# A change to a kernel

A Trainium2 kernel in Tile. Each change is traced through the code before it is run; then its result is given, and at the end why.

## The inputs

From the reference program:

~~~python
D_MODEL = 1024
BATCH = 1
SEQ = 2048
DEPTH = 1
CHUNK = 64
MIX_WIDTH = D_MODEL
POOL_WIDTH = MIX_WIDTH // 2
POOL_WINDOWS = (2, 4, 8, 16)
POOL_GROUPS = len(POOL_WINDOWS)
POOL_GROUP_DIM = POOL_WIDTH // POOL_GROUPS
DN_WIDTH = MIX_WIDTH - POOL_WIDTH
DN_HEADS = 4
DN_HEAD_DIM = DN_WIDTH // DN_HEADS
CONV_K = 4
IN_COLS = POOL_WIDTH + 4 * DN_WIDTH + 2 * DN_HEADS
MEM_LEN = 256
XA_HEADS = 4
XA_HEAD_DIM = D_MODEL // XA_HEADS
D_FF = 4 * D_MODEL
EPS = 1e-6
kernel_name = "hymba_pool_gdn_memxattn_layer"
_drawn_inputs = setup_inputs
def setup_inputs(seed: int = 0) -> dict:
    key = jax.random.key(seed)
    ks = jax.random.split(key, 24)
    def nrm(k, shape, scale):
        return jax.random.normal(k, shape, jnp.float32) * scale
    def gain(k, shape):
        return 1.0 + 0.05 * jax.random.normal(k, shape, jnp.float32)
    L = DEPTH
    return {
        "x": nrm(ks[0], (BATCH, SEQ, D_MODEL), 1.0),
        "mem": nrm(ks[1], (BATCH, MEM_LEN, D_MODEL), 1.0),
        "norm_mix_g": gain(ks[2], (L, D_MODEL)),
        "w_in": nrm(ks[3], (L, D_MODEL, IN_COLS), D_MODEL ** -0.5),
        "w_pool": nrm(ks[4], (L, POOL_GROUPS, POOL_GROUP_DIM, POOL_GROUP_DIM), POOL_GROUP_DIM ** -0.5),
        "pool_scale": gain(ks[5], (L, POOL_WIDTH)),
        "conv_w": nrm(ks[6], (L, CONV_K, 3 * DN_WIDTH), CONV_K ** -0.5),
        "a_log": jnp.log(jax.random.uniform(ks[7], (L, DN_HEADS), jnp.float32, 1.0, 16.0)),
        "dt_bias": 0.5 + 0.1 * jax.random.normal(ks[8], (L, DN_HEADS), jnp.float32),
        "dn_out_norm_g": gain(ks[9], (L, DN_HEAD_DIM)),
        "w_out": nrm(ks[10], (L, MIX_WIDTH, D_MODEL), MIX_WIDTH ** -0.5),
        "norm_xattn_g": gain(ks[11], (L, D_MODEL)),
        "mem_norm_g": gain(ks[12], (L, D_MODEL)),
        "w_xq": nrm(ks[13], (L, D_MODEL, D_MODEL), D_MODEL ** -0.5),
        "w_xk": nrm(ks[14], (L, D_MODEL, D_MODEL), D_MODEL ** -0.5),
        "w_xv": nrm(ks[15], (L, D_MODEL, D_MODEL), D_MODEL ** -0.5),
        "w_xo": nrm(ks[16], (L, D_MODEL, D_MODEL), D_MODEL ** -0.5),
        "norm_mlp_g": gain(ks[17], (L, D_MODEL)),
        "w_up": nrm(ks[18], (L, D_MODEL, D_FF), D_MODEL ** -0.5),
        "w_down": nrm(ks[19], (L, D_FF, D_MODEL), D_FF ** -0.5),
        "final_norm_g": gain(ks[20], (D_MODEL,)),
    }
def setup_inputs(seed=0):
    import zlib
    import numpy as np
    out = dict(_drawn_inputs(seed))
    spreads = {}
    factors = {'dt_bias': 8.0,
     'dn_out_norm_g': 3.243,
     'norm_xattn_g': 8.0,
     'mem_norm_g': 8.0,
     'norm_mlp_g': 6.526}
    for name, (base, spread) in spreads.items():
        noise = np.random.default_rng([zlib.crc32(name.encode()), seed]).standard_normal(out[name].shape)
        drawn = base * np.exp(spread * noise) if base else spread * noise
        out[name] = __import__('jax').numpy.asarray(drawn.astype(out[name].dtype))
    for name, factor in factors.items():
        out[name] = (out[name] * factor).astype(out[name].dtype)
    return out
~~~

## The kernel

This version passes the check below. Parts that the changes do not touch are left out, as marked.

~~~python
from contextlib import ExitStack
import concourse.bass as bass
import concourse.tile as tile
from concourse import bass_utils, mybir
from concourse.masks import make_identity
from concourse._compat import with_exitstack
F32 = mybir.dt.float32
F32R = mybir.dt.float32r
BF16 = mybir.dt.bfloat16
AF = mybir.ActivationFunctionType
ALU = mybir.AluOpType
P = 128
S = 2048
D = 1024
DFF = 4096
MEM = 256
H = 4
TB = 512
NB = S // TB
NT = TB // P
KC = D // P
EPS = 1e-6
WINDOWS = (2, 4, 8, 16)
C_U, C_Q, C_K, C_V, C_Z = 0, 512, 1024, 1536, 2048
SW = 1056
G1, K1, K2, Q1, V1, HN, VO, TS, ND, PD = 3, 3, 2, 4, 5, (17, 17, 17, 16), 4, 0, 3, 1
@with_exitstack
def hymba_layer(ctx: ExitStack, tc: tile.TileContext, x, mem, norm_mix_g, w_in, w_pool, pool_scale, conv_w,
# ... lines 29 to 35 left out
    wp = ctx.enter_context(tc.tile_pool(name="wp", bufs=3))
    sm = ctx.enter_context(tc.tile_pool(name="sm", bufs=2))
    dram = ctx.enter_context(tc.tile_pool(name="dram", bufs=1, space=bass.MemoryType.DRAM))
    ps_acc = ctx.enter_context(tc.tile_pool(name="ps_acc", bufs=4, space=bass.MemoryType.PSUM))
    ps_tr = ctx.enter_context(tc.tile_pool(name="ps_tr", bufs=2, space=bass.MemoryType.PSUM))
    ps_dl = ctx.enter_context(tc.tile_pool(name="ps_dl", bufs=2, space=bass.MemoryType.PSUM))
    yT_d = [dram.tile([D, TB], F32, tag=f"yT_d{i}", name=f"yT_d{i}") for i in range(NB)]
    wop_d = dram.tile([TB, D], F32, tag="wop_d", name="wop_d")
    wqk_d = dram.tile([D, D], F32, tag="wqk_d", name="wqk_d")
    vwo_d = dram.tile([D, D], F32, tag="vwo_d", name="vwo_d")
    kTm_d = dram.tile([D, MEM], F32, tag="kTm_d", name="kTm_d")
    vTm_d = dram.tile([D, MEM], F32, tag="vTm_d", name="vTm_d")
    NS = NB // 2
# ... lines 49 to 55 stand in the diff
    def acc_tile(nm):
        return ps_acc.tile([P, 512], F32, tag="acc", name=nm)
    def tr_tile(nm):
        return ps_tr.tile([P, 512], F32, tag="tr", name=nm)
    def dl_tile(nm):
        return ps_dl.tile([P, 512], F32, tag="dl", name=nm)
    ident = const.tile([P, P], F32, tag="ident", name="ident")
    make_identity(nc, ident)
    ones = const.tile([P, P], F32, tag="ones", name="ones")
    nc.vector.memset(ones, 1.0)
    mhalf = const.tile([P, 16], F32, tag="mhalf", name="mhalf")
    nc.vector.memset(mhalf, -0.5)
    def wsplit(src, a, n, nm):
        raw = wp.tile([P, SW], F32, tag="w32", name=f"ws_{nm}")[:, :a * n]
        nc.sync.dma_start(raw.rearrange("p (a n) -> p a n", a=a), src)
        hi = wp.tile([P, SW], F32R, tag="whi", name=f"wh_{nm}")[:, :a * n]
        lo = wp.tile([P, SW], F32R, tag="wlo", name=f"wl_{nm}")[:, :a * n]
        split_ps(hi, lo, raw)
        return hi.rearrange("p (a n) -> p a n", a=a), lo.rearrange("p (a n) -> p a n", a=a)
    def split_ps(hi, lo, ps, gain=None):
        if gain is None:
            nc.scalar.copy(hi, ps)
            nc.vector.tensor_tensor(lo, ps, hi.bitcast(F32), ALU.subtract)
        else:
            nc.scalar.activation(hi, ps, AF.Copy, scale=gain)
            nc.vector.scalar_tensor_tensor(lo, ps, gain, hi.bitcast(F32), ALU.mult, ALU.subtract)
    def mm3(ps, lh, ll, rh, rl, first, last):
        nc.tensor.matmul(ps, lhsT=lh, rhs=rh, start=first, stop=False)
        nc.tensor.matmul(ps, lhsT=lh, rhs=rl, start=False, stop=False)
        nc.tensor.matmul(ps, lhsT=ll, rhs=rh, start=False, stop=last)
    def powmh(dst, src, add):
        nc.scalar.activation(dst, src, AF.Copy, bias=add)
        nc.gpsimd.tensor_tensor(dst, dst, mhalf[:, :dst.shape[-1]], ALU.pow)
    def rms_scale(dst, src, nm):
        ss = sm.tile([P, 1], F32, tag="ss", name=f"ss_{nm}", bufs=4)
        nc.scalar.activation(dst, src, AF.Square, scale=1.0 / 32, accum_out=ss)
        rs = sm.tile([P, 1], F32, tag="rs", name=f"rs_{nm}", bufs=4)
        powmh(rs, ss, EPS)
        return rs
# ... lines 95 to 99 left out
    cvp = rctx.enter_context(tc.tile_pool(name="cvp", bufs=2, side="right"))
    def quad(w, kh, nh):
        return w[kh * TB:(kh + 1) * TB, nh * TB:(nh + 1) * TB]
    def y_mat(key):
        if key in ("s", "v"):
            return wqk_d if key == "s" else vwo_d
        i = int(key[1])
        return n3_d[i] if key[0] == "n" else w_down[i * D:(i + 1) * D, :]
    def y_half(key, kh):
        if key == "o":
            return wop_d if kh == 0 else w_out[TB:D, :]
# ... lines 111 to 117 stand in the diff
        def fetch(u):
            c, h = units[u]
            t_ = alloc(f"cb_{key}_{u}")
            v = t_.rearrange("p (b a n) -> p b a n", b=2, a=2)
# ... lines 122 to 132 stand in the diff
            v = t_.rearrange("p (j n) -> p j n", j=4)
            y11, y12, y21, y22 = v[:, 0], v[:, 1], v[:, 2], v[:, 3]
            eng.tensor_tensor(y11, y12, y11, ALU.subtract)
            eng.tensor_tensor(y12, y22, y12, ALU.subtract)
            eng.tensor_tensor(y22, y22, y11, ALU.subtract)
            eng.tensor_tensor(y21, y21, y22, ALU.subtract)
            nc.gpsimd.dma_start(place(sums_d[key]), v)
            yield
    with ExitStack() as actx:
        dp = actx.enter_context(tc.tile_pool(name="dp", bufs=1))
        d2 = actx.enter_context(tc.tile_pool(name="d2", bufs=2))
        sma = actx.enter_context(tc.tile_pool(name="sma", bufs=2))
        def transposed_operand(src_tiles, ntok, gain, nm):
            res = []
            per = 512 // ntok
            for d0 in range(0, KC, per):
                hi = hp.tile([P, 512], F32R, tag="hhi", name=f"hhi_{nm}_{d0}")
                lo = hp.tile([P, 512], F32R, tag="hlo", name=f"hlo_{nm}_{d0}")
                for dd in range(per):
                    d = d0 + dd
                    pt = tr_tile(f"ptr_{nm}_{d}")
                    for t, st in enumerate(src_tiles):
                        nc.tensor.transpose(pt[:, t * P:(t + 1) * P], st[:, d * P:(d + 1) * P], ident)
                    sl = slice(dd * ntok, (dd + 1) * ntok)
                    split_ps(hi[:, sl], lo[:, sl], pt[:, :ntok], gain[:, d:d + 1])
                    res.append((hi[:, sl], lo[:, sl]))
# ... lines 159 to 166 left out
        def dense(gen):
# ... lines 168 to 174 left out
        def x_load(b):
            bk = Blk()
            bk.xts = []
            for t in range(NT):
                xt = xp.tile([P, D], F32, tag="xt", name=f"xt_{b}_{t}")
                nc.sync.dma_start(xt, x[b * TB + t * P:b * TB + (t + 1) * P, :])
                jk = d2.tile([P, D], BF16, tag="jk", name=f"jk_{b}_{t}", bufs=1)
                rs = rms_scale(jk, xt, f"x{b}_{t}")
                nc.vector.tensor_scalar_mul(xt, xt, rs)
                bk.xts.append(xt)
# ... lines 185 to 195 left out
        nc.gpsimd.affine_select(out=inc4, in_=inc4, pattern=[[0, H], [1, P]], base=0, channel_multiplier=-1,
                                compare_op=ALU.is_ge, fill=0.0)
        gt = dp.tile([P, P], F32, tag="gt", name="gt")
        nc.gpsimd.memset(gt, 1.0)
        nc.gpsimd.affine_select(out=gt, in_=gt, pattern=[[-1, P]], base=-1, channel_multiplier=1,
                                compare_op=ALU.is_ge, fill=0.0)
# ... lines 202 to 238 left out
        def proj_tm(b, bk, c0, n, done):
# ... lines 240 to 243 left out
            for t in range(NT):
# ... lines 245 to 249 left out
                done(t, ps)
                yield
        def proj_cm(b, bk, c0, done):
            for cc in range(0, 512, 256):
                ws = [wsplit(w_in_v[:, 4 * i:4 * i + 4, c0 + cc:c0 + cc + 256], 4, 256, f"in{b}_{c0 + cc}_{i}")
                      for i in range(2)]
                for c in range(2):
# ... lines 257 to 263 left out
                    done(cc // P + c, ps)
                    yield
        def gates(b, bk):
            ba = bk.ba
            bb, aa = ba[:, :, 0:4], ba[:, :, 4:8]
            nc.vector.tensor_tensor(aa, aa, dtb.unsqueeze(1).broadcast_to([P, NT, H]), ALU.add)
            ab = sma.tile([P, NT, 8], F32, tag="ab", name=f"ab_{b}")
            nc.vector.scalar_tensor_tensor(ab, ba, -1.0, ba, ALU.mult, ALU.max)
# ... lines 272 to 277 left out
            nc.vector.reciprocal(den, den)
            beta = sma.tile([P, NT, H], F32, tag="beta", name=f"beta_{b}")
            nc.vector.tensor_tensor(beta, mnb, den, ALU.mult)
            nc.scalar.activation(ab, ab, AF.Ln, bias=1.0)
            gg = sma.tile([P, NT, H], F32, tag="gg", name=f"gg_{b}")
            nc.vector.scalar_tensor_tensor(gg, aa, 0.0, ab[:, :, 4:8], ALU.max, ALU.add)
            nc.vector.tensor_tensor(gg, gg, nega.unsqueeze(1).broadcast_to([P, NT, H]), ALU.mult)
            lnb = sma.tile([P, NT, H], F32, tag="lnb", name=f"lnb_{b}")
            nc.vector.scalar_tensor_tensor(lnb, bb, 0.0, ab[:, :, 0:4], ALU.min, ALU.subtract)
            bk.at = at = [dp.tile([P, H, P], F32, tag=f"at{t}", name=f"at{t}_{b}") for t in range(NT)]
            gs = [sma.tile([P, NT, H], F32R, tag=f"gs{i}", name=f"gs{i}_{b}", bufs=1) for i in range(2)]
            nc.scalar.copy(gs[0], gg)
            nc.vector.tensor_tensor(gs[1], gg, gs[0].bitcast(F32), ALU.subtract)
            def masked(t):
                res = []
                for i, tag in enumerate(("gm", "hx")):
                    m_ = d2.tile([P, H, P], F32R, tag=tag, name=f"gm{i}_{b}_{t}")
                    nc.gpsimd.tensor_tensor(m_, inc4, gs[i].bitcast(F32)[:, t, :].unsqueeze(2).broadcast_to([P, H, P]),
                                            ALU.mult)
                    res.append(m_)
# ... lines 298 to 311 left out
            nc.vector.tensor_tensor(bk.kds, tail, beta, ALU.mult)
            bk.gates = True
            for t in range(NT):
# ... lines 315 to 317 left out
                if t + 2 < NT:
                    ms_.append(masked(t + 2))
                for h in range(H):
                    nc.scalar.activation(at[t][:, h, :], pd[:, h * P:(h + 1) * P], AF.Exp, bias=lnb[:, t, h:h + 1])
                nc.gpsimd.tensor_tensor(at[t], at[t], inc4, ALU.mult)
                yield
            bk.decay = True
        def conv_silu(b, ps, ch, dst):
            raw = cvp.tile([P, 527], F32, tag="raw", name=f"raw_{b}_{ch}")
            nc.gpsimd.tensor_copy(raw[:, 0:3], halo[:, ch, :])
            nc.scalar.copy(raw[:, 3:515], ps)
            if b < NB - 1:
                nc.gpsimd.tensor_copy(halo[:, ch, :], raw[:, 512:515])
            ac = cvp.tile([P, 527], F32, tag="cac", name=f"cac_{b}_{ch}")
            a5 = ac[:, :512]
            nc.vector.tensor_scalar_mul(a5, raw[:, 0:512], g_cv[:, 0, ch:ch + 1])
            for j in range(1, 4):
                nc.vector.scalar_tensor_tensor(a5, raw[:, j:j + 512], g_cv[:, j, ch:ch + 1], a5, ALU.mult, ALU.add)
# ... lines 336 to 341 left out
        def sumsq(pt, nm):
            ss = sma.tile([P, NT], F32, tag="sq4", name=f"sq4_{nm}", bufs=6)
            for t in range(NT):
                jk = d2.tile([P, P], BF16, tag="jq", name=f"jq_{nm}_{t}")
                nc.scalar.activation(jk, pt[:, t * P:(t + 1) * P], AF.Square, accum_out=ss[:, t:t + 1])
            return ss
        def k_head(b, bk, h, ps):
# ... lines 349 to 352 left out
            ss = sumsq(pt, f"k{b}_{h}")
            rk = sma.tile([P, NT], F32, tag="rk", name=f"rk_{b}_{h}", bufs=4)
            powmh(rk, ss, EPS)
            kd = bk.kd
            nc.vector.tensor_tensor(kd[:, h], pt.rearrange("p (t c) -> p t c", t=NT),
                                    rk.unsqueeze(2).broadcast_to([P, NT, P]), ALU.mult)
# ... lines 359 to 362 left out
            nc.scalar.copy(bk.kT[:, h, :], pk)
            bk.nk += 1
            while not hasattr(bk, "gates"):
                yield
            nc.gpsimd.tensor_tensor(kd[:, h], kd[:, h], bk.kds[:, :, h:h + 1].broadcast_to([P, NT, P]), ALU.mult)
        def q_head(b, bk, h, ps):
# ... lines 369 to 371 left out
            ss = sumsq(pt, f"q{b}_{h}")
            nc.gpsimd.tensor_scalar(bk.sq[:, :, h], ss, float(P), float(P) * EPS, ALU.mult, ALU.add)
            bk.nq += 1
        def v_head(b, bk, h, ps):
# ... lines 376 to 379 left out
            nc.scalar.copy(bk.vv[:, h], pt.rearrange("p (t c) -> p t c", t=NT))
            bk.nv += 1
        def inverse(b, bk):
            while bk.nk < H or not hasattr(bk, "decay"):
                yield
            yield
            UT = bk.UT = dp.tile([P, 16, P], F32, tag="UT", name=f"UT_{b}")
            for t in range(NT):
# ... lines 388 to 391 left out
                nc.vector.tensor_tensor(UT[:, 4 * t:4 * t + 4, :], pu.rearrange("p (h c) -> p h c", h=H), bk.at[t],
                                        ALU.mult)
            ub = dp.tile([64, 32, 32], F32, tag="ub", name=f"ub_{b}")
            dU = dram.tile([4, 16, 32, 32], F32, tag="dU", name=f"dU_{b}", bufs=2)
            for q4 in range(4):
                sl = slice(32 * q4, 32 * q4 + 32)
                nc.scalar.dma_start(dU[q4].rearrange("m r c -> r m c"), UT[sl, :, sl])
# ... lines 399 to 403 left out
            with tc.high_priority():
                for i in range(31, 0, -1):
                    w = 32 - i
                    tv = tb[:, :i * w].rearrange("p (r c) -> p r c", r=i)
                    nc.vector.tensor_tensor(tv, ub[:, 0:i, i:i + 1].broadcast_to([64, i, w]),
                                            xb[:, i:i + 1, i:32].broadcast_to([64, i, w]), ALU.mult)
                    nc.vector.tensor_tensor(xb[:, 0:i, i:32], xb[:, 0:i, i:32], tv, ALU.subtract)
            dX = dram.tile([4, 16, 32, 32], F32, tag="dX", name=f"dX_{b}", bufs=2)
            nc.scalar.dma_start(dX.rearrange("q m r c -> (q m) r c"), xb)
            for q4 in range(4):
                sl = slice(32 * q4, 32 * q4 + 32)
                nc.scalar.dma_start(Dm[sl, :, sl], dX[q4].rearrange("m r c -> r m c"))
            yield from hold(HN[b])
            threads.append(horner(b, bk, (0, 2)))
            threads.append(horner(b, bk, (1, 3)))
        def horner(b, bk, ts):
            UT = bk.UT
            for t in ts:
# ... lines 422 to 435 left out
                cur = Dm[:, m4, :]
                for it in range(3):
# ... lines 438 to 447 left out
                    cur = nx
# ... lines 449 to 462 left out
        def chain(b, bk):
            while not (hasattr(bk, "qk") and bk.nv == H):
                yield
            vv, kT, qT, kd, at, UT = bk.vv, bk.kT, bk.qT, bk.kd, bk.at, bk.UT
            for t in range(NT):
# ... lines 468 to 471 left out
                if not fst:
# ... lines 473 to 484 left out
                    nc.vector.tensor_tensor(oq, p2.rearrange("p (h c) -> p h c", h=H),
                                            bk.gam[:, t, :].unsqueeze(2).broadcast_to([P, H, P]), ALU.mult)
# ... lines 487 to 492 left out
                nc.scalar.copy(wv, p3.rearrange("p (h c) -> p h c", h=H))
                yield
                if not (b == NB - 1 and t == NT - 1):
# ... lines 496 to 501 left out
                    else:
                        for h in range(H):
                            nc.vector.scalar_tensor_tensor(Sst[:, h, :], Sst[:, h, :], bk.tot[:, t, h:h + 1],
                                                           p5[:, h * P:(h + 1) * P], ALU.mult, ALU.add)
                p4 = (dl_tile if b == NB - 1 else acc_tile)(f"p4_{b}_{t}")
                for h in range(H):
                    nc.tensor.matmul(p4[:, h * P:(h + 1) * P], lhsT=at[t][:, h, :], rhs=wv[:, h, :],
# ... lines 509 to 512 left out
                else:
                    nc.vector.tensor_tensor(ov, p4.rearrange("p (h c) -> p h c", h=H), oq, ALU.add)
                threads.append(y_tile(b, bk, t))
                yield
        def y_tile(b, bk, t):
# ... lines 518 to 524 left out
            nc.gpsimd.tensor_tensor(s2, sq[:, t, :], sq[:, t, :], ALU.mult)
            nc.gpsimd.tensor_tensor(s2, s2, ms, ALU.mult)
            nc.gpsimd.tensor_scalar(s2, s2, 1.0 / P, EPS, ALU.mult, ALU.add)
            nc.gpsimd.tensor_tensor(s2, s2, mhalf[:, :H], ALU.pow)
            nc.gpsimd.tensor_tensor(s2, s2, sq[:, t, :], ALU.mult)
            while bk.nz < NT:
                yield
            nc.gpsimd.tensor_tensor(zt[t], zt[t], s2.unsqueeze(2).broadcast_to([P, H, P]), ALU.mult)
            nc.vector.tensor_tensor(zt[t], zt[t], ov, ALU.mult)
# ... lines 534 to 540 left out
            nc.scalar.dma_start(yT_d[b][TB:D, t * P:(t + 1) * P].rearrange("(h p) s -> p h s", p=P), yst)
        def pool_group(b, g, ps):
            w = WINDOWS[g]
            raw = cvp.tile([P, 527], F32, tag="raw", name=f"rawu_{b}_{g}")
            nc.gpsimd.tensor_copy(raw[:, 0:15], uhalo[:, g, :])
            nc.scalar.copy(raw[:, 15:527], ps)
            if b < NB - 1:
                nc.gpsimd.tensor_copy(uhalo[:, g, :], raw[:, 512:527])
            cur, sh, off = raw, 1, 0
            while sh < w:
                nxt = cvp.tile([P, 527], F32, tag="cac" if sh in (1, 4) else "sT", name=f"pl_{b}_{g}_{sh}")
                off += sh
                nc.gpsimd.tensor_tensor(nxt[:, off:527], cur[:, off:527], cur[:, off - sh:527 - sh], ALU.add)
                cur, sh = nxt, sh * 2
            po = cvp.tile([P, 527], F32, tag="cac", name=f"po_{b}_{g}")
            nc.vector.scalar_tensor_tensor(po[:, 0:512], cur[:, 15:527], 1.0 / w, raw[:, 15:527],
                                           ALU.mult, ALU.subtract)
            if b == 0:
                nc.vector.tensor_tensor(po[:, 0:w], cur[:, 15:15 + w], invc[:, 0:w], ALU.mult)
                nc.vector.tensor_tensor(po[:, 0:w], po[:, 0:w], raw[:, 15:15 + w], ALU.subtract)
# ... lines 561 to 565 left out
        def w_pool_out():
# ... lines 567 to 574 left out
            nxt = transposed(0)
            yield
            for g in range(4):
                wpT = nxt
                if g < 3:
                    nxt = transposed(g + 1)
                for hf in range(2):
                    wo = ht(f"wo_{g}_{hf}")
                    nc.sync.dma_start(wo, w_out[g * P:(g + 1) * P, hf * 512:(hf + 1) * 512])
                    wn = ht(f"wn_{g}_{hf}")
                    pw = acc_tile(f"pw_{g}_{hf}")
                    nc.tensor.matmul(pw, lhsT=wpT, rhs=wo, start=True, stop=True)
                    nc.scalar.copy(wn, pw)
                    nc.scalar.dma_start(wop_d[g * P:(g + 1) * P, hf * 512:(hf + 1) * 512], wn)
                yield
        def mem_proj(wsrc, dst, nm):
            mts = []
            for t in range(2):
                ss = sma.tile([P, 2], F32, tag="ss2", name=f"ss2_{nm}_{t}")
                halves = []
                for i in range(2):
# ... lines 596 to 598 left out
                    nc.scalar.activation(jk, mt, AF.Square, scale=1.0 / 32, accum_out=ss[:, i:i + 1])
                    halves.append(mt)
                rs = sma.tile([P, 1], F32, tag="rs", name=f"rsm_{nm}_{t}", bufs=4)
                nc.gpsimd.tensor_tensor(rs, ss[:, 0:1], ss[:, 1:2], ALU.add)
                powmh(rs, rs, EPS)
                for mt in halves:
                    nc.vector.tensor_scalar_mul(mt, mt, rs)
                mts.append(halves)
            yield
            mT = []
            for d0 in range(0, KC, 2):
                hi = hp.tile([P, 512], F32R, tag="hhi", name=f"mhi_{nm}_{d0}")
                lo = hp.tile([P, 512], F32R, tag="hlo", name=f"mlo_{nm}_{d0}")
                for dd in range(2):
# ... lines 613 to 617 left out
                    sl = slice(dd * MEM, (dd + 1) * MEM)
                    split_ps(hi[:, sl], lo[:, sl], pt[:, :MEM], g_mem[:, d:d + 1])
                    mT.append((hi[:, sl], lo[:, sl]))
# ... lines 621 to 623 left out
            for cc in range(0, D, 256):
                ws = [wsplit(wv_[:, 4 * i:4 * i + 4, cc:cc + 256], 4, 256, f"{nm}_{cc}_{i}") for i in range(2)]
                og = ht(f"{nm}og_{cc}")
                for c in range(2):
# ... lines 628 to 632 left out
                    nc.scalar.copy(og[:, c * MEM:(c + 1) * MEM], ps[:, :MEM])
                    yield
                nc.scalar.dma_start(dv_[:, cc // P:cc // P + 2, :], og.rearrange("p (k m) -> p k m", k=2))
        def mem_load(src, nm):
            sv = src.rearrange("(k p) m -> p k m", p=P)
            res = []
            for i in range(4):
                raw = ht(f"{nm}st_{i}")
                nc.sync.dma_start(raw.rearrange("p (k m) -> p k m", k=2), sv[:, 2 * i:2 * i + 2, :])
                hi = hp.tile([P, 512], F32R, tag="hhi", name=f"{nm}hi_{i}")
                lo = hp.tile([P, 512], F32R, tag="hlo", name=f"{nm}lo_{i}")
                split_ps(hi, lo, raw)
                res += [(hi[:, c * MEM:(c + 1) * MEM], lo[:, c * MEM:(c + 1) * MEM]) for c in range(2)]
            return res
        def mem_qk():
# ... lines 648 to 650 left out
            def prep(h):
                qs = []
                for i in range(4):
                    q_ = ht(f"wq_{h}_{i}").rearrange("p (k e) -> p k e", k=2)
                    nc.sync.dma_start(q_, wq_v[:, 2 * i:2 * i + 2, h * 256:(h + 1) * 256])
                    qs.append(q_)
                wqT = []
                for e in range(2):
                    hi = wp.tile([P, SW], F32R, tag="whi", name=f"wqh_{h}_{e}")
                    lo = wp.tile([P, SW], F32R, tag="wlo", name=f"wql_{h}_{e}")
                    for i in range(2):
# ... lines 662 to 665 left out
                        split_ps(hi[:, i * 512:(i + 1) * 512], lo[:, i * 512:(i + 1) * 512], pt)
                    wqT.append((hi, lo))
                return wqT
            for h in range(H):
                wqT = prep(h)
                yield
                for k in range(KC):
# ... lines 673 to 679 left out
                    nc.scalar.copy(og[:, k % 2, :], ps[:, :MEM])
# ... lines 681 to 684 left out
        def mem_vo():
            vTm = mem_load(vTm_d, "lv")
            for h in range(H):
                ws = [wsplit(w_xo[(2 * h + e) * P:(2 * h + e + 1) * P, :].unsqueeze(1), 1, D, f"xo_{h}_{e}")
                      for e in range(2)]
                for mc in range(2):
                    for hf in range(2):
# ... lines 692 to 698 left out
                        nc.scalar.copy(og, ps)
# ... lines 700 to 707 left out
        def sums_out():
            for c in range(4):
                ys = [ht(f"so_{c}_{i}") for i in range(4)]
                for i, y_ in enumerate(ys):
                    nc.sync.dma_start(y_, y_quad("o", i // 2, i % 2)[c * P:(c + 1) * P, :])
                y11, y12, y21, y22 = ys
                nc.gpsimd.tensor_tensor(y11, y12, y11, ALU.subtract)
                nc.gpsimd.tensor_tensor(y12, y22, y12, ALU.subtract)
                nc.gpsimd.tensor_tensor(y22, y22, y11, ALU.subtract)
                nc.gpsimd.tensor_tensor(y21, y21, y22, ALU.subtract)
                for i, y_ in enumerate(ys):
                    nc.gpsimd.dma_start(sums_d["o"][i, c // 2, :, c % 2 * TB:(c % 2 + 1) * TB], y_)
                yield
        for b in range(NB):
            bk = nxt_blk
            bk.nk = bk.nq = bk.nv = bk.nz = 0
            bk.T = set()
# ... lines 725 to 735 left out
            dense(proj_tm(b, bk, C_Z + 256, 264, z2_done))
            threads.append(gates(b, bk))
            bk.kT = dp.tile([P, H, TB], F32, tag="kT", name=f"kT_{b}")
            bk.kd = dp.tile([P, H, NT, P], F32, tag="kd", name=f"kd_{b}")
            dense(proj_cm(b, bk, C_K, lambda h, ps: threads.append(k_head(b, bk, h, ps))))
            threads.append(inverse(b, bk))
            bk.qT = dp.tile([P, H, TB], F32, tag="qT", name=f"qT_{b}")
            bk.sq = sma.tile([P, NT, H], F32, tag="sq", name=f"sq_{b}")
            dense(proj_cm(b, bk, C_Q, lambda h, ps: threads.append(q_head(b, bk, h, ps))))
            threads.append(qk(b, bk))
            bk.vv = dp.tile([P, H, NT, P], F32, tag="vv", name=f"vv_{b}")
            dense(proj_cm(b, bk, C_V, lambda h, ps: threads.append(v_head(b, bk, h, ps))))
            threads.append(chain(b, bk))
            dense(proj_cm(b, bk, C_U, lambda g, ps: pool_group(b, g, ps)))
            dense(proj_tm(b, bk, C_Z, 256, z1_done))
            if b + 1 < NB:
                nxt_blk = x_load(b + 1)
            if b == 0:
                dense(mem_proj(w_xk, kTm_d, "xk"))
                dense(w_pool_out())
            elif b == 1:
                dense(beside(mem_proj(w_xv, vTm_d, "xv"), sums_out()))
            elif b == 2:
                dense(mem_qk())
            else:
                while any(th.gi_code.co_name.endswith("_head") for th in threads):
                    step()
                rctx.close()
                winT = rctx.enter_context(tc.tile_pool(name="winT", bufs=2, side="right", reuse_waits="tile"))
        first = {}
        def prep_first():
            for nm in ("sh", "sl", "th", "tl"):
                first[nm] = [winT.tile([P, D], F32R, tag=nm, name=f"{nm}_f{i}") for i in range(2)]
            for c in range(4):
                for src, hi, lo in ((yT_d[0], "sh", "sl"), (wop_d, "th", "tl")):
                    raw = ht(f"rf_{hi}_{c}")
# ... lines 772 to 779 stand in the diff
            step()
        for _ in range(4):
            next(pf)
            step()
        while threads:
            step()
    hpl = ctx.enter_context(tc.tile_pool(name="hpl", bufs=8, reuse_waits="tile"))
    ap_ = ctx.enter_context(tc.tile_pool(name="ap", bufs=10, reuse_waits="tile"))
    wx = ctx.enter_context(tc.tile_pool(name="wx", bufs=2, reuse_waits="tile"))
    tr = ctx.enter_context(tc.tile_pool(name="tr", bufs=3, reuse_waits="tile"))
# ... lines 790 to 792 left out
    macros = [(kind, sb, 0) for kind in "osv" for sb in range(NS)]
    macros += [(kind, sb, g) for sb in range(NS) for g in range(DFF // D) for kind in "ud"]
# ... lines 795 to 797 left out
    def wtile(pool, tag, nm, dt=F32, **kw):
        return pool.tile([P, D], dt, tag=tag, name=nm, **kw)
    nraw = [0]
    def loads(n):
        mc, j = steps[n]
        kind, sb, g = mc
        m, nm = mac[mc], f"{n}"
        if kind != "d" and j in (1, 2):
            for q in {1: ("11", "21"), 2: ("12", "22")}[j]:
                k0, c0 = (TB if q[1] == "2" else 0), int(q[0]) - 1
                if kind == "u":
                    src = wup_v[:, k0 // P:k0 // P + 4, g * D + c0 * TB:g * D + (c0 + 1) * TB]
                else:
                    src = {"o": yT_d, "s": n1_d, "v": pT_d}[kind]
                    src = src[2 * sb + c0] if kind == "o" else src[sb][:, c0 * TB:(c0 + 1) * TB]
                    src = src[k0:k0 + TB, :].rearrange("(k p) n -> p k n", p=P)
                m[q] = []
                for i in range(2):
                    t_ = wp.tile([P, SW], F32, tag=("w32", "whi", "wlo")[nraw[0] % 3], name=f"x{q}_{nm}_{i}")[:, :D]
                    nraw[0] += 1
                    nc.sync.dma_start(t_.rearrange("p (k f) -> p k f", k=2), src[:, 2 * i:2 * i + 2, :])
                    m[q].append(t_)
        if n == 0:
            return
        key = {"u": f"n{sb}", "d": f"w{g}"}.get(kind, kind)
        T = m.setdefault("T", {})[j] = []
        for i in range(2):
            if n == 1 and i == 0:
                t_ = wp.tile([P, SW], F32, tag="wlo", name=f"t_{nm}_{i}")[:, :D]
            else:
                t_ = wtile(tr, "tr", f"t_{nm}_{i}")
            if j in (1, 2, 3):
                kh, nh = {1: (0, 0), 2: (1, 0), 3: (1, 1)}[j]
                src = y_quad(key, kh, nh)[i * 2 * P:(i + 1) * 2 * P, :]
                nc.sync.dma_start(t_.rearrange("p (k n) -> p k n", k=2), src.rearrange("(k p) n -> p k n", p=P))
            else:
                nc.sync.dma_start(t_, sums_d[key][{5: 0, 7: 1, 4: 2, 6: 3}[j], i])
            T.append(t_)
    def prep(n):
        mc, j = steps[n]
        kind, sb, g = mc
        m, nm = mac[mc], f"{n}"
        if kind == "d" and j == 1:
            up = mac["u", sb, g]
            m["11"], m["12"], m["21"], m["22"] = up["c11"], up["c21"], up["c12"], up["c22"]
# ... lines 843 to 862 stand in the diff
        mc = macros[k]
        kind = mc[0]
        m = mac[mc]
        eng = nc.vector if kind == "d" or k <= NA else nc.gpsimd
        if part == 0:
            for i in range(2):
                eng.tensor_tensor(m["21"][i], m["11"][i], m["21"][i], ALU.subtract)
        elif part == 1:
            m["N"] = [wtile(ap_, "a", f"n_{k}_{i}") if kind == "d" else wtile(wx, "wn", f"n_{k}_{i}") for i in range(2)]
            for i in range(2):
                eng.tensor_tensor(m["N"][i], m["22"][i], m["21"][i], ALU.subtract)
        elif part == 2:
            for i in range(2):
                eng.tensor_tensor(m["11"][i], m["N"][i], m["11"][i], ALU.add)
        else:
            for i in range(2):
                eng.tensor_tensor(m["12"][i], m["12"][i], m["N"][i], ALU.subtract)
    NA = 2 * 3
    cur = {}
    def rows(kind, sb):
        pool, tag = (hpl, "h") if sb == 0 or kind == "d" else (ap_, "a")
        res = [wtile(pool, tag, f"{kind}r{sb}_{t}") for t in range(8)]
        if kind != "s":
            src = x[sb * D:(sb + 1) * D, :] if kind == "o" else h_d[sb]
            for t in range(8):
                nc.sync.dma_start(res[t], src[t * P:(t + 1) * P, :])
        return res
# ... lines 890 to 896 stand in the diff
        kind, sb, g = mc
        m, nm = mac[mc], f"{n}"
        if kind == "d" and g == DFF // D - 1 and j == 1:
            m["gf"] = [prp.tile([P, TB], F32, tag="pw", name=f"gf{sb}_{i}") for i in range(2)]
            for i in range(2):
                nc.sync.dma_start(m["gf"][i], final_norm_g[i * TB:(i + 1) * TB].partition_broadcast(P))
        S, T = m["S"].pop(j), m["TT"].pop(j)
        alpha = j in (1, 6, 7, 4)
        key = "A" if alpha else "B"
        start, last = j in (1, 2, 5), j in (4, 2, 3)
        if start:
            if alpha:
                m[key] = [acc_tile(f"A{nm}_{t}") for t in range(4)]
            else:
                m[key] = [(tr_tile if t < 2 else dl_tile)(f"B{nm}_{t}") for t in range(4)]
        for t in range(4):
            ps = m[key][t]
            for c in range(4):
                sh, sl = S[c // 2]
                th, tl = T[c // 2]
                a0, b0 = c % 2 * TB + t * P, c % 2 * TB
                for i_, (l_, r_) in enumerate(((sh, th), (sh, tl), (sl, th))):
# ... lines 919 to 921 left out
            yield lambda t=t, ps=ps: {"u": evac_up, "s": evac_sc}.get(kind, evac_add)(n, j, t, ps)
    def evac_up(n, j, t, ps):
        m, nm = mac[steps[n][0]], f"{n}"
        q = {1: "c11", 2: "c11", 6: "c12", 7: "c22", 5: "c22", 4: "c21", 3: "c12"}[j]
        if t == 0 and q not in m:
            m[q] = [wtile(ap_, "a", f"{q}_{nm}_{i}") for i in range(2)]
        whole = m[q][t // 2]
        o_ = whole[:, t % 2 * TB:t % 2 * TB + TB]
        if j in (1, 6, 7):
            nc.scalar.copy(o_, ps)
# ... lines 932 to 934 left out
        else:
            nc.vector.tensor_tensor(o_, ps, o_, ALU.add)
        if t % 2 == 1:
            def rest():
                if j != 4:
                    nc.scalar.activation(whole, whole, AF.Relu)
                nc.scalar.activation(whole, whole, AF.Square)
            return rest
    PLACE = {1: (0, 0), 2: (0, 0), 6: (0, 1), 7: (4, 1), 5: (4, 1), 4: (4, 0), 3: (0, 1)}
    def evac_add(n, j, t, ps):
        (kind, sb, g), _ = steps[n]
# ... lines 946 to 952 stand in the diff
            for i, gf in enumerate(mac[kind, sb, g]["gf"]):
                hv = h_[:, i * TB:(i + 1) * TB]
                nc.vector.scalar_tensor_tensor(hv, hv, rs, gf, ALU.mult, ALU.mult)
            nc.sync.dma_start(out[sb * D + (r + t) * P:sb * D + (r + t + 1) * P, :], h_)
    def evac_sc(n, j, t, ps):
        (kind, sb, g), _ = steps[n]
        r, c0 = PLACE[j]
        pr = cur[kind, sb][r + t][:, c0 * TB:(c0 + 1) * TB]
        if j in (1, 6, 7):
            nc.scalar.copy(pr, ps)
            return
        src = ps
        if j != 4:
            nc.vector.tensor_tensor(pr, ps, pr, ALU.add)
            src = pr
        sv, pv = [v.rearrange("p (h m) -> p h m", h=2) for v in (src, pr)]
        mx = sm.tile([P, 2], F32, tag="mx", name=f"mx{n}_{t}", bufs=4)
        nc.vector.tensor_reduce(mx, sv, mybir.AxisListType.X, ALU.max)
        rs, nrs = rowsc[sb, r // 4]
        nc.vector.tensor_scalar_mul(mx, mx, nrs[:, t:t + 1])
        def rest():
            sx = sm.tile([P, 2], F32, tag="sx", name=f"sx{n}_{t}", bufs=4)
            for i in range(2):
                nc.scalar.activation(pv[:, i, :], sv[:, i, :], AF.Exp, bias=mx[:, i:i + 1], scale=rs[:, t:t + 1],
                                     accum_out=sx[:, i:i + 1])
            def scaled():
                nc.vector.reciprocal(sx, sx)
                nc.scalar.activation(pv[:, 0, :], pv[:, 0, :], AF.Copy, scale=sx[:, 0:1])
                if sb == 0:
                    nc.scalar.activation(pv[:, 1, :], pv[:, 1, :], AF.Copy, scale=sx[:, 1:2])
                else:
                    nc.vector.tensor_scalar_mul(pv[:, 1, :], pv[:, 1, :], sx[:, 1:2])
            return scaled
        return rest
    rowsc = {}
    def squares(kind, sb, half):
        hs = cur[kind, sb][4 * half:4 * half + 4]
        ss = sm.tile([P, 4], F32, tag="ss4", name=f"ss{kind}{sb}_{half}", bufs=2)
# ... lines 991 to 1001 stand in the diff
                                      for i in range(2)]
# ... lines 1003 to 1010 stand in the diff
        for half in (1, 0):
            dst = {"o": n1_d, "s": pT_d, "v": n3_d}[kind][sb][:, half * TB:(half + 1) * TB]
            src = cur[kind, sb][4 * half:4 * half + 4]
            for d0 in range(0, KC, 2):
                pts = []
                for d in (d0, d0 + 1):
                    pt = (tr_tile if d % 2 else dl_tile)(f"pt{kind}{sb}_{half}_{d}")
                    for t in range(4):
                        nc.tensor.transpose(pt[:, t * P:(t + 1) * P], src[t][:, d * P:(d + 1) * P], ident)
                    pts.append((d, pt))
                def out_(pts=pts):
                    for d, pt in pts:
                        nr = prp.tile([P, TB], F32, tag="pw", name=f"nr{kind}{sb}_{half}_{d}")
                        if d % 2 == 0:
                            if gain is None:
                                nc.scalar.copy(nr, pt)
                            else:
                                nc.scalar.activation(nr, pt, AF.Copy, scale=gain[:, d:d + 1])
                        elif gain is None:
                            nc.vector.tensor_copy(nr, pt)
                        else:
                            nc.vector.tensor_scalar_mul(nr, pt, gain[:, d:d + 1])
# ... lines 1033 to 1064 stand in the diff
        normed = side and macros[k - 1][0] != "s"
        if side and idx == 0:
            tu[k] = turned(*macros[k - 1][:2])
# ... lines 1068 to 1080 stand in the diff
                if normed and idx == 0:
# ... lines 1082 to 1117 stand in the diff
            loads(n + 2)
        if n + 1 < len(steps):
            for _ in prep(n + 1):
                pass
        if idx == 0:
            if k > NA + 1:
                open_rows(k)
            adds(k, 0)
            adds(k, 1)
        elif idx == 1:
            adds(k, 2)
            adds(k, 3)
        sum_units(k, idx)
        for ev in chains(n):
            after(after(after([ev])))
# ... lines 1133 to 1135 left out
    m0["S"] = {1: list(zip(first["sh"], first["sl"]))}
    m0["TT"] = {1: list(zip(first["th"], first["tl"]))}
    loads(2)
    open_rows(0)
    for ev in chains(0):
        after(after(after([ev])))
# ... lines 1142 to 1144 left out
    for _ in prep(1):
        pass
    adds(0, 0)
    adds(0, 1)
    E_ = mybir.EngineType
    with tc.manual_schedule(engines={E_.PE}):
        with tc.manual_schedule(engines={E_.Activation, E_.DVE, E_.Pool}):
            for n in range(1, 7 * (NA + 1)):
                step_fixed(n)
            close_fixed()
        for n in range(7 * (NA + 1), len(steps)):
# ... lines 1156 to 1159 left out
_OUTS = [((1, S, D), 'float32')]
def kernel(**inputs):
# ... lines 1162 to 1168 left out
    for name in _INS:
        a = _np.ascontiguousarray(inputs[name])
        arrays[f"in_{name}_dram"] = a
        args.append(nc.dram_tensor(f"in_{name}_dram", a.shape, _mybir.dt.from_np(a.dtype), kind="ExternalInput").ap())
    for i, (shape, dtype) in enumerate(_OUTS):
        dt = _mybir.dt.from_np(_np.dtype(dtype))
        args.append(nc.dram_tensor(f"out_{i}_dram", shape, dt, kind="ExternalOutput").ap())
# ... lines 1176 to 1180 left out
~~~

## The check

Each version is built for the chip and then run in the instruction-level simulator with its race detector on. The run must end, and the outputs must be finite and agree with the reference within bounds. A version can fail by a data race, a semaphore race, a deadlock, NaN or inf, wrong values, a read of memory that it has not written, or a refusal by the build. The simulator fills memory that was never written with NaN and refuses most reads of bytes that still belong to an earlier tile. Tile gives a tile its slot at its first write; tiles of one tag take their slots in the order in which the code first writes them, while other ready work may be reordered; a deadlock over slots is found when the kernel is built. The race detector takes semaphore waits and drains, with what follows from them, as order. Queue order serves between TensorE's matmuls and transposes, except in the row-tile case below; on another engine it does not order a compute instruction's write after an earlier compute instruction's read, whatever the distance. It also counts as data races, when nothing orders them, two engines on one PSUM bank and 32-partition quadrant, reads included; two matmuls from different row tiles of one tiling mode into one bank and quadrant; and two Pool instructions in which different Q7 cores both read or both write the same 16 partitions, the cores being counted from each operand's start partition. A wait on an engine's compute instruction covers its earlier compute instructions. Most reads of SBUF or PSUM bytes last written under another tensor's name are refused, padding included.

## Change 1, to the kernel above

~~~diff
--- before.py
+++ after.py
@@ -49,7 +49,7 @@
     h_d = [dram.tile([D, D], F32, tag=f"h_d{i}", name=f"h_d{i}") for i in range(NS)]
     n1_d, pT_d, n3_d = [[dram.tile([D, D], F32, tag=f"{nm}{i}", name=f"{nm}{i}") for i in range(NS)]
                         for nm in ("n1_d", "pT_d", "n3_d")]
-    lo_d = {key: dram.tile([7, 2, P, D], F32, tag=f"lo_{key}", name=f"lo_{key}") for key in "osv"}
+    lo_d = {key: dram.tile([7, 2, P, D], F32, tag=f"lo_{key}", name=f"lo_{key}") for key in "sv"}
     LO = {1: 0, 2: 1, 3: 2, 5: 3, 7: 4, 4: 5, 6: 6}
     sums_d = {key: dram.tile([4, 2, P, D], F32, tag=f"sums_{key}", name=f"sums_{key}")
               for key in ["o", "s", "v"] + [f"n{i}" for i in range(NS)] + [f"w{i}" for i in range(DFF // D)]}
@@ -111,7 +111,7 @@
         return y_mat(key)[kh * TB:(kh + 1) * TB, :]
     def y_quad(key, kh, nh):
         return y_half(key, kh)[:, nh * TB:(nh + 1) * TB]
-    def sums(key, alloc, eng):
+    def sums(key, alloc, eng, depth, stop):
         W = TB // 2
         src = [y_half(key, kh).rearrange("(c p) (a n) -> c p a n", p=P, a=2) for kh in range(2)]
         units = [(c, h) for c in range(4) for h in range(2)]
@@ -122,11 +122,15 @@
             for b in range(2):
                 nc.gpsimd.dma_start(v[:, b], src[b][c, :, :, h * W:(h + 1) * W])
             return t_
-        nxt = fetch(0)
+        ready = []
+        def fill(u, n, end):
+            while len(ready) < n and u + len(ready) < end:
+                ready.append(fetch(u + len(ready)))
         for u, (c, h) in enumerate(units):
-            t_ = nxt
-            if u + 1 < len(units):
-                nxt = fetch(u + 1)
+            end = len(units) if u >= stop else stop
+            fill(u, depth, end)
+            t_ = ready.pop(0)
+            fill(u + 1, depth, end)
             c0 = c % 2 * TB + h * W
             def place(dst):
                 return dst[:, c // 2, :, c0:c0 + W].rearrange("j p n -> p j n")
@@ -772,8 +776,6 @@
                     nc.sync.dma_start(raw, src[c * P:(c + 1) * P, 0:TB])
                     sl = slice(c % 2 * TB, (c % 2 + 1) * TB)
                     split_ps(first[hi][c // 2][:, sl], first[lo][c // 2][:, sl], raw)
-                if c % 2 == 1:
-                    nc.sync.dma_start(lo_d["o"][0, c // 2], first["tl"][c // 2].bitcast(F32))
                 yield
         pf = prep_first()
         for _ in mem_vo():
@@ -843,20 +845,20 @@
         raw = m[{1: "11", 2: "12", 6: "N", 7: "21", 5: "11", 4: "22", 3: "12"}[j]]
         S, T = m.setdefault("S", {}).setdefault(j, []), m.setdefault("TT", {}).setdefault(j, [])
         w_ = win[(n + 1) % 2]
-        known = kind in "osv" and sb > 0
+        known = kind in "sv" and sb > 0
         for i in range(2):
             T.append([wtile(w_, a, f"{a}_{nm}_{i}", F32R) for a in ("th", "tl")])
             if known:
                 nc.gpsimd.dma_start(T[i][1].bitcast(F32), lo_d[kind][LO[j], i])
         for i in range(2):
             S.append([wtile(w_, a, f"{a}_{nm}_{i}", F32R) for a in ("sh", "sl")])
-            split_ps(*S[i], raw[i])
+            nc.scalar.copy(S[i][0], raw[i])
+            nc.scalar.copy(T[i][0], m["T"][j][i])
             yield
-            if known:
-                nc.scalar.copy(T[i][0], m["T"][j][i])
-            else:
-                split_ps(*T[i], m["T"][j][i])
-                if kind in "osv":
+            nc.vector.tensor_tensor(S[i][1], raw[i], S[i][0].bitcast(F32), ALU.subtract)
+            if not known:
+                nc.vector.tensor_tensor(T[i][1], m["T"][j][i], T[i][0].bitcast(F32), ALU.subtract)
+                if kind in "sv":
                     nc.sync.dma_start(lo_d[kind][LO[j], i], T[i][1].bitcast(F32))
             yield
     def adds(k, part):
@@ -890,7 +892,9 @@
     def open_rows(k):
         if k < len(macros):
             kind, sb, g = macros[k]
-            if kind in "osv" or (kind == "d" and g == 0):
+            if kind == "d" and g == 0 and sb == 0:
+                cur[kind, sb] = cur["v", sb]
+            elif kind in "osv" or (kind == "d" and g == 0):
                 cur[kind, sb] = rows(kind, sb)
     def chains(n):
         mc, j = steps[n]
@@ -946,7 +950,11 @@
         r, c0 = PLACE[j]
         h_ = cur[kind, sb][r + t]
         sl = slice(c0 * TB, c0 * TB + TB)
-        nc.vector.tensor_tensor(h_[:, sl], ps, h_[:, sl], ALU.add)
+        if kind == "d":
+            nc.vector.scalar_tensor_tensor(h_[:, sl], ps, rowsc["v", sb, r // 4][:, t:t + 1], h_[:, sl],
+                                           ALU.mult, ALU.add)
+        else:
+            nc.vector.tensor_tensor(h_[:, sl], ps, h_[:, sl], ALU.add)
         if kind == "d" and g == DFF // D - 1 and j in (4, 3):
             jk = jp.tile([P, D], BF16, tag="jk", name=f"fj{sb}_{r + t}")
             rs = rms_scale(jk, h_, f"f{sb}_{r + t}")
@@ -991,11 +999,16 @@
         for t, h_ in enumerate(hs):
             jk = jp.tile([P, D], BF16, tag="jk", name=f"nj{kind}{sb}_{half}_{t}")
             nc.scalar.activation(jk, h_, AF.Square, scale=1.0 / 32, accum_out=ss[:, t:t + 1])
-            nc.sync.dma_start(h_d[sb][(4 * half + t) * P:(4 * half + t + 1) * P, :], h_)
+            if kind == "o" or sb > 0:
+                nc.sync.dma_start(h_d[sb][(4 * half + t) * P:(4 * half + t + 1) * P, :], h_)
             if t == 1:
                 yield
-        rs = sm.tile([P, 4], F32, tag="rs4", name=f"rs{kind}{sb}_{half}", bufs=2)
-        powmh(rs, ss, EPS)
+        if kind == "o":
+            rs = sm.tile([P, 4], F32, tag="rs4", name=f"rs{kind}{sb}_{half}", bufs=2)
+            powmh(rs, ss, EPS)
+        else:
+            rowsc["v", sb, half] = rs = sm.tile([P, 4], F32, tag="rv", name=f"rv{sb}_{half}", bufs=4)
+            nc.vector.tensor_scalar_add(rs, ss, EPS)
         yield
         if kind == "o":
             rowsc[sb, half] = pair = [sm.tile([P, 4], F32, tag=f"rw{i}", name=f"rw{i}_{sb}_{half}", bufs=4)
@@ -1003,8 +1016,7 @@
             nc.vector.tensor_scalar_mul(pair[0], rs, 0.0625)
             nc.vector.tensor_scalar_mul(pair[1], rs, -0.0625)
         else:
-            for t, h_ in enumerate(hs):
-                nc.vector.tensor_scalar_mul(h_, h_, rs[:, t:t + 1])
+            nc.vector.reciprocal(rs, rs)
         yield
     def turned(kind, sb):
         gain = {"o": g_xat, "s": None, "v": g_mlp}[kind]
@@ -1033,32 +1045,40 @@
                         nc.sync.dma_start(dst[d * P:(d + 1) * P, :], nr)
                 yield out_
     plan = {}
+    dense = (4, 4, 4, 5, 5, 5, 6, 6)
+    late = (3, 3, 4, 4, 5, 5, 6, 6)
     full = (2, 2, 3, 3, 4, 4, 5, 5)
-    late = (3, 3, 4, 4, 5, 5, 6, 6)
-    for k, i, where in (("s", 0, full), ("v", 1, full), ("n0", 5, (4, 4, 4, 5, 5, 5, 6, 6)), ("w0", 6, late),
-                        ("w1", 7, full), ("n1", 8, late), ("w2", 9, full), ("w3", 11, full)):
-        alloc = {0: lambda nm: wtile(ap_, "a", nm), 5: lambda nm: wtile(hpl, "h", nm)}
-        alloc = alloc.get(max(i - 1, 0) if i < 2 else i, lambda nm: wtile(wx, "wn", nm))
-        for idx in where:
-            plan.setdefault((i, idx), []).append((k, alloc))
-    gens = {}
-    def sum_units(i, idx, half=None):
+    for k, where in (("s", [(0, i) for i in (1, 2, 2, 3, 3, 4, 4, 5)]),
+                     ("v", [(b, i) for b in (1, 3) for i in (3, 4, 5, 6)]),
+                     ("w0", [(2, i) for i in (1, 3, 4, 5)] + [(6, i) for i in (3, 4, 5, 6)]),
+                     ("n0", [(5, i) for i in dense]), ("w1", [(7, i) for i in full]),
+                     ("n1", [(8, i) for i in late]), ("w2", [(9, i) for i in full]), ("w3", [(11, i) for i in full])):
+        for at in where:
+            plan.setdefault(at, []).append(k)
+    gens, now = {}, [0]
+    def side_tile(nm):
+        if now[0] < NA and not (nm[:5] == "cb_n0" and nm[-1] in "135"):
+            return wtile(ap_, "a", nm)
+        return wtile(wx, "wn", nm)
+    def sum_units(i, idx, t=None):
         todo = plan.get((i, idx), ())
-        if half is not None:
-            todo = todo[:1] if half == 0 else todo[1:]
-        for k, alloc in todo:
+        now[0] = i
+        if t is not None:
+            todo = todo[max(t - 4 + len(todo), 0):max(t - 3 + len(todo), 0)]
+        for k in todo:
             if k not in gens:
-                gens[k] = sums(k, alloc, nc.vector if i <= NA else nc.gpsimd)
+                gens[k] = sums(k, side_tile, nc.vector if i <= NA else nc.gpsimd, 3 if k in ("s", "n0") else 1,
+                               4 if k in ("v", "w0") else 0)
             next(gens[k])
     held, sq, tu = [], {}, {}
-    then, outs = [], []
+    second, then, outs = [], [], []
     def after(fs):
         return [r_ for r_ in [f_() for f_ in fs] if r_ is not None]
     def step_fixed(n):
         k, idx = divmod(n, 7)
         mc = macros[k]
         loads(n + 2)
-        if idx == 5 and (k < NA or k == NA):
+        if idx == 5:
             open_rows(k + 1)
         pr = prep(n + 1)
         side = 0 < k <= NA
@@ -1068,13 +1088,15 @@
         for t, ev in enumerate(chains(n)):
             if t < 2:
                 next(pr, None)
+            done, exps, scal = outs[:], second[:], then[:]
+            outs[:] = []
+            after(done)
+            second[:] = after(held)
+            held[:] = []
+            then[:] = after(exps)
+            if t < 2:
                 next(pr, None)
-            done = outs[:]
-            outs[:] = []
-            if t < 2:
-                after(done)
-            second = after(held)
-            held[:] = []
+            after(scal)
             if t == 1:
                 for _ in pr:
                     pass
@@ -1082,36 +1104,32 @@
                     next(sq[k - 1, 1])
                 if normed and idx == 1:
                     next(sq[k - 1, 0])
-                if 0 < idx < 3:
-                    adds(k, idx + 1)
-            third = after(second)
-            if t > 1:
-                after(done)
-            after(then)
-            then[:] = third
+            if t == 2 and 0 < idx < 3:
+                adds(k, idx + 1)
             if side and (idx, t) in ((0, 2), (0, 3), (2, 0), (2, 1), (2, 2), (2, 3), (3, 0), (3, 1)):
                 outs.append(next(tu[k]))
             held.append(ev)
             if k < NA and mc[0] != "s" and idx == 6:
-                if t == 1:
+                if t == 2:
                     sq[k, 1] = squares(mc[0], mc[1], 1)
-                if t in (1, 2):
+                if t in (2, 3):
                     next(sq[k, 1])
             if normed and idx == 0:
                 if t == 1:
                     sq[k - 1, 0] = squares(*macros[k - 1][:2], 0)
                 if t in (1, 2):
                     next(sq[k - 1, 0])
-            if idx == 6 and k < NA and t % 2 == 1:
-                adds(k + 1, t // 2)
-            if t % 2 == 1:
-                sum_units(k, idx, t // 2)
+            if idx == 6 and k < NA and t > 1:
+                adds(k + 1, t - 2)
+            sum_units(k, idx, t)
     def close_fixed():
-        second = after(held)
-        third = after(second)
+        for _ in range(4):
+            then_, exps = then[:], second[:]
+            second[:] = after(held)
+            held[:] = []
+            then[:] = after(exps)
+            after(then_)
         after(outs)
-        after(then)
-        after(third)
     def step_free(n):
         k, idx = divmod(n, 7)
         if n + 2 < len(steps):
~~~

### Trace

1. The hunks in order.
 - `lo_d` loses key "o"; keys "s" and "v" stay.
 - `sums` gains `depth, stop` and a `ready` list filled by `fill`.
 - `prep_first` drops its store to `lo_d["o"]`.
 - `prep` uses `"sv"` for known lows, and its ScalarE copies are grouped ahead of its VectorE subtractions.
 - `open_rows` makes `cur["d",0]` the rows of `cur["v",0]` (pool `hpl`, tag "h", 8 slots).
 - `evac_add` multiplies "d" results by `rowsc["v", sb, r // 4]`.
 - `squares` skips the v0 store to `h_d`. For "v" it makes tag "rv" (bufs=4) and takes a reciprocal in place of row scaling.
 - `plan` and `side_tile` move side tiles to `ap_` tag "a" (10 slots) or `wx` tag "wn" (2 slots).
 - `step_fixed` and `close_fixed` re-time the delayed closures.

2. Does any read of `lo_d["o"]` survive? In `prep`, both the load and the store are now guarded by "sv" (`known = kind in "sv" and sb > 0`, and `if kind in "sv":`). For "o" with sb=1, `if not known` computes the low part, so T[i][1] is written. Closed by that line.

3. Is leaving the v rows unnormalised the same mathematics? The up path applies Relu and then Square, so a positive row factor r leaves it as r². The new factor is `tensor_scalar_add(rs, ss, EPS)` followed by `reciprocal`, which is 1/(ms+eps) = r². Each "d" evacuation adds `ps * factor` to one destination row, with r in {0, 4} choosing the half and t the column. Down is linear, so scaling every partial by the destination row's factor is exact apart from rounding. `scalar_tensor_tensor` has one PSUM tensor input, and its scalar is an SBUF [P,1]; the Trainium skill's PSUM page allows one PSUM tensor input. Four "rv" tiles (2 sb × 2 halves) fit bufs=4. Closed.

4. Who writes the rows that "d" uses? For sb=0 they are the v0 rows, no longer scaled in place, so they hold h. For sb=1, `if kind == "o" or sb > 0` still stores h to `h_d[1]`, which `rows("d",1)` loads. Closed. One consequence is that the v0 rows keep all 8 "h" slots from macro 4 to macro 13, so n0 side tiles can no longer use `hpl`. The new allocator does avoid it.

5. Closure timing. An evacuation runs one t after its chain, `rest` one later and `scaled` one later again. For s1, j=4 at the last t of idx 5 (taking the `PLACE` order 1,2,6,7,5,4,3 as the step order; the list itself is left out) is finished by (6,2). `turned` reads half 1 at idx 0 of the next macro. `close_fixed` repeats four times, enough for three stages. `squares` for half 1 starts at (6,2), after the last idx 5 evacuation at (6,0). No fault appears here.

6. Slots for "s", macro 0, depth 3, stop 0. At u=0, `fill(0,3,8)` fetches 0, 1 and 2; the pop takes 0; `fill(1,3,8)` fetches 3. Four tiles are live. The o0 rows are in "h", so "a" has ten slots for them. The plan gives u0 at idx 1, u1 and u2 at idx 2, and u3 and u4 at idx 3, so the last fetch is at idx 3. The o1 rows (8 of "a") open at idx 5, with only unit 7 still to process. Closed.

7. Slots for "v" and "w0", depth 1, stop 4. In macro 1 the o1 rows hold 8 of "a". At most the current and the next unit are live, 8+2 = 10. At u=3, `fill(4,1,4)` stops on 4<4, so nothing stays held between macros. At u=4 `end` becomes 8 and fetching restarts, again with two live. In macro 2 "w0" does the same beside the o1 rows. In macro 6, `now[0] < NA` is false, so "w0" goes to "wn": N of macro 6 is free once `adds(6,3)` and `prep` of j=6 are past, and units start at idx 3. Closed.

8. Slots for "n0", macro 5, depth 3. `dense` gives (5,4): u0, u1, u2; (5,5): u3, u4, u5; (5,6): u6, u7. Since now[0]=5<6, only names ending in 1, 3 or 5 go to "wn"; units 0, 2, 4, 6 and 7 go to "a". The v1 rows came from `rows("v",1)` into "a", opened at (4,5), and macro 5 evacuates into them, so 8 slots are taken and 2 remain.
 - u0: live 0,1,2,3; "a" has 0,2; "wn" has 1,3. Fits.
 - u1: fetch 4; "a" has 2,4, unit 0 having been stored. Fits.
 - u2: fetch 5; "a" has 2,4; "wn" has 3,5. Fits.
 - u3: fetch 6; "a" has 4,6; "wn" has 3,5. Fits.
 - u4: pop 4, ready is [5,6], and `fill(5,3,8)` tests 2<3 and 5+2<8, so it fetches 7. "a" must hold 4, 6 and 7 beside 8 rows: 11 tiles for 10 slots.

9. Can tile 7's slot become free before its first write? Its candidates are the v1 rows, unit 4 and unit 6. The v1 rows are read by `squares` and by `turned` in macro 6, both later. Unit 6 is subtracted and stored at (5,6), later. Unit 4 is nearest: its subtractions follow on VectorE, and its last reader is `nc.gpsimd.dma_start(place(sums_d[key]), v)`. That is later in code than `fetch(7)`, itself `nc.gpsimd.dma_start(v[:, b], ...)`. Both are issued from Pool, whose order is fixed by `manual_schedule(engines={E_.Activation, E_.DVE, E_.Pool})`. Fetch 7 therefore waits for a store standing behind it on the same queue.

10. Could another pool or release rescue it? Unit 3's "wn" slot is free by then, but `nm[-1] in "135"` excludes "7". Before the change the n0 tiles sat in "h", with only one unit prefetched. `reuse_waits="tile"` concerns waits on reused memory, and `bufs=10` adds no slot. The order on Pool is a cycle over slots, unless the fixed Pool order does not bind DMA issues.

11. "n1" and "w1" to "w3" use depth 1 in "wn", two live, with stop 0. The dense reads of `n3_d[0]` at (5,4) follow the last `turned` output, run at (3,2). These add no fault.

12. Weighing: the arithmetic, row lifetimes and closure timing hold. The n0 prefetch needs an eleventh "a" tile at (5,5), unit 4, on every schedule that keeps Pool order. The forecast is a slot deadlock, met when the kernel is built.

Verdict before the run: it deadlocks (chance of passing: 14 in 100).

### Result

The version deadlocked.

~~~text
DeadlockException: Deadlock detected!
Tile x21_56_0_14815 (needed by I-14816, InstDMACopy from kernel.py::820) is waiting for a slot of tag 'whi' of pool 'wp' (bufs=3); all of that tag's slots are held by x11_42_1_13447, x12_43_0_13546, x22_43_1_13552.
Tile x11_56_1_14813 (needed by I-14814, InstDMACopy from kernel.py::820) is waiting for a slot of tag 'w32' of pool 'wp' (bufs=3); all of that tag's slots are held by x11_42_0_13445, x21_42_1_13451, x22_43_0_13550.
Tile x21_56_1_14817 (needed by I-14818, InstDMACopy from kernel.py::820) is waiting for a slot of tag 'wlo' of pool 'wp' (bufs=3); all of that tag's slots are held by x11_56_0_14811, x12_43_1_13548, x21_42_0_13449.
Tile cb_n0_7_13520 (needed by I-13521, InstDMACopy from kernel.py::123) is waiting for a slot of tag 'a' of pool 'ap' (bufs=10); all of that tag's slots are held by cb_n0_4_13416, cb_n0_6_13499, vr1_0_12712, vr1_1_12713, vr1_2_12714, vr1_3_12715, vr1_4_12716, vr1_5_12717, vr1_6_12718, vr1_7_12719.
Tile dr1_0_19090 (needed by I-19098, InstDMACopy from kernel.py::890) is waiting for a slot of tag 'h' of pool 'hpl' (bufs=8); all of that tag's slots are held by vr0_0_11915, vr0_1_11916, vr0_2_11917, vr0_3_11918, vr0_4_11919, vr0_5_11920, vr0_6_11921, vr0_7_11922.
Tile n_6_1_13649 (needed by I-13651, InstTensorTensor from kernel.py::875) is waiting for a slot of tag 'wn' of pool 'wx' (bufs=2); all of that tag's slots are held by cb_n0_5_13437, n_6_0_13648.
Tile ptv1_1_2_13767 (needed by I-13768, InstMatmult from kernel.py::1031) is waiting for a slot of tag 'dl' of pool 'ps_dl' (bufs=2); all of that tag's slots are held by B39_3_13343, ptv1_1_0_13730.
If the tiles on a line above must be live at the same time, raise bufs= for their tag or give some of them another tag.
  line 1194, in kernel: with _tile.TileContext(nc) as tc:
~~~

## Trying a fix

Steps 8 and 9 found it: `cb_n0_7` needs tag 'a' while `vr1_0` to `vr1_7`, `cb_n0_4` and `cb_n0_6` hold all ten. A shorter "n0" lookahead must delay that fetch past unit 4's store; moving it to 'wn' would block `n_6_1`.

~~~diff
--- before.py
+++ after.py
@@ -1068,5 +1068,5 @@
         for k in todo:
             if k not in gens:
-                gens[k] = sums(k, side_tile, nc.vector if i <= NA else nc.gpsimd, 3 if k in ("s", "n0") else 1,
+                gens[k] = sums(k, side_tile, nc.vector if i <= NA else nc.gpsimd, {"s": 3, "n0": 2}.get(k, 1),
                                4 if k in ("v", "w0") else 0)
             next(gens[k])
~~~

At depth 2, unit 4 holds 4 and 6 in 'a' and 5 in 'wn'. Unit 5 then fetches 7 after unit 4's store, so 'a' holds the eight rows, 6 and 7. Unit 5 finishes before `adds(6, 1)`, leaving both 'wn' slots for `n_6_0` and `n_6_1`. Units 0 to 3 also fit. The remaining risk is a fault in macro 6 or later, which the deadlock hid; the slot counts there appear to close. Chance of passing: 82 in 100.

The patched version passed the check.

The run agrees with the slot counts, and no later fault showed; the patched version was not run on a chip. The patch cures the fault for the check: unit 4's store now precedes the fetch of unit 7. It gives up one unit of lookahead in "n0", while "s" keeps 3. The run did not try the 'wn' alternative, which rests on the count alone.

## Why change 1 failed

The deciding rule comes from the code and the message: a tag's tiles share `bufs` slots, and a fetch that stands ahead of the store releasing its slot never starts when the queue's order is fixed. Before the change these lines were protected twice: "n0" had its tiles in `hpl`, away from the v1 rows, and only the next unit was fetched ahead.

On a chip. The build stops while the instructions are being ordered, so no program exists and nothing reaches a chip.

The trace in hindsight. Steps 8 and 9 decided it, and both hold. Step 5 took the step order from `PLACE`, since the list itself is left out. Step 10 left open whether the fixed Pool order binds DMA issues; the deadlock shows that the later store did not pass this fetch. The patched version supports the closings of steps 2 to 7 and 11 in the simulator, since it changes only the depth of "n0".

To carry over. When a prefetch depth grows and its tiles are split by name between two pools, count the live tiles per tag at every unit, the last fetch included, beside the long-lived rows of that tag, and check that the release does not stand behind the fetch on a fixed queue.
